# A change to a kernel

A Trainium2 kernel in Tile for eight cores. Each change is traced through the code before it is run; then its result is given, and at the end why.

## The inputs

From the reference program:

~~~python
D_MODEL = 1024
BATCH = 1
SEQ = 2048
DEPTH = 1
MLA_HEADS = 4
MLA_NOPE = 128
MLA_ROPE = 64
MLA_V = 128
Q_LORA = D_MODEL // 4
KV_LORA = D_MODEL // 8
MLA_QK = MLA_NOPE + MLA_ROPE
MLA_WIDTH = MLA_HEADS * MLA_V
DIFF_HEADS = 4
DIFF_D = 64
DIFF_V = 2 * DIFF_D
DIFF_QK_WIDTH = DIFF_HEADS * 2 * DIFF_D
DIFF_WIDTH = DIFF_HEADS * DIFF_V
MIX_WIDTH = MLA_WIDTH + DIFF_WIDTH
IN_WIDTH = Q_LORA + KV_LORA + MLA_ROPE + 2 * DIFF_QK_WIDTH + DIFF_WIDTH
SPLITS = (Q_LORA, Q_LORA + KV_LORA, Q_LORA + KV_LORA + MLA_ROPE,
          Q_LORA + KV_LORA + MLA_ROPE + DIFF_QK_WIDTH,
          Q_LORA + KV_LORA + MLA_ROPE + 2 * DIFF_QK_WIDTH)
D_FF = 4 * D_MODEL
N_BUCKETS = 32
MAX_DISTANCE = 128
ROPE_THETA = 10000.0
EPS = 1e-6
Q_BLOCK = 128
kernel_name = "hybrid_mla_diffattn_encoder_layer"
_drawn_inputs = setup_float32
def setup_float32(seed: int = 0) -> dict:
    key = jax.random.key(0)
    ks = jax.random.split(key, 24)
    f32 = jnp.float32
    def w(k, shape, fan_in):
        return jax.random.normal(k, shape, f32) * fan_in ** -0.5
    def gain(k, shape):
        return 1.0 + 0.02 * jax.random.normal(k, shape, f32)
    L = DEPTH
    return {
        "x": jax.random.normal(ks[0], (BATCH, SEQ, D_MODEL), f32),
        "attn_norm_w": gain(ks[1], (L, D_MODEL)),
        "w_in": w(ks[2], (L, D_MODEL, IN_WIDTH), D_MODEL),
        "q_a_norm_w": gain(ks[3], (L, Q_LORA)),
        "w_uq": w(ks[4], (L, Q_LORA, MLA_HEADS * MLA_QK), Q_LORA),
        "kv_a_norm_w": gain(ks[5], (L, KV_LORA)),
        "w_ukv": w(ks[6], (L, KV_LORA, MLA_HEADS * (MLA_NOPE + MLA_V)), KV_LORA),
        "mla_q_norm_w": gain(ks[7], (L, MLA_QK)),
        "mla_k_norm_w": gain(ks[8], (L, MLA_QK)),
        "diff_q_norm_w": gain(ks[9], (L, DIFF_D)),
        "diff_k_norm_w": gain(ks[10], (L, DIFF_D)),
        "lambda_q1": 0.1 * jax.random.normal(ks[11], (L, DIFF_D), f32),
        "lambda_k1": 0.1 * jax.random.normal(ks[12], (L, DIFF_D), f32),
        "lambda_q2": 0.1 * jax.random.normal(ks[13], (L, DIFF_D), f32),
        "lambda_k2": 0.1 * jax.random.normal(ks[14], (L, DIFF_D), f32),
        "diff_out_norm_w": gain(ks[15], (L, DIFF_V)),
        "w_out": w(ks[16], (L, MIX_WIDTH, D_MODEL), MIX_WIDTH),
        "mlp_norm_w": gain(ks[17], (L, D_MODEL)),
        "w_up": w(ks[18], (L, D_MODEL, D_FF), D_MODEL),
        "w_down": w(ks[19], (L, D_FF, D_MODEL), D_FF),
        "rel_bias": 0.5 * jax.random.normal(ks[20], (N_BUCKETS, DIFF_HEADS), f32),
    }
def setup_float32(seed=0):
    import zlib
    import numpy as np
    out = dict(_drawn_inputs(seed))
    spreads = {}
    factors = {'q_a_norm_w': 8.0,
     'kv_a_norm_w': 8.0,
     'mla_q_norm_w': 8.0,
     'mla_k_norm_w': 8.0,
     'diff_q_norm_w': 4.787,
     'diff_k_norm_w': 4.698,
     'lambda_k2': 2.838,
     'diff_out_norm_w': 27.606,
     'mlp_norm_w': 9.249}
    for name, (base, spread) in spreads.items():
        noise = np.random.default_rng([zlib.crc32(name.encode()), seed]).standard_normal(out[name].shape)
        drawn = base * np.exp(spread * noise) if base else spread * noise
        out[name] = __import__('jax').numpy.asarray(drawn.astype(out[name].dtype))
    for name, factor in factors.items():
        out[name] = (out[name] * factor).astype(out[name].dtype)
    return out
def setup_inputs():
    return {k: jnp.asarray(v).astype(jnp.bfloat16) for k, v in setup_float32(0).items()}
~~~

## The kernel

This version passes the check below. Parts that the changes do not touch are left out, as marked.

~~~python
import math
import ml_dtypes
import numpy as np
import concourse.bass as bass
from concourse import mybir
BF = mybir.dt.bfloat16
HF = mybir.dt.float16
F32 = mybir.dt.float32
AF = mybir.ActivationFunctionType
ALU = mybir.AluOpType
AX = mybir.AxisListType
EPS = 1e-6
ALL = [list(range(8))]
LAM_INIT = 0.2
# ... lines 15 to 20 stand in the diff
def input_shard_spec():
    return {"rel_bias": (None, ("core_a", "core_b"))}
def _bucket(rel):
    ret = np.where(rel > 0, 16, 0)
    n = np.abs(rel)
# ... lines 26 to 32 left out
def _tables():
    bf = ml_dtypes.bfloat16
    inv = np.float32(10000.0) ** (-np.arange(0, 64, 2, dtype=np.float32) / np.float32(64))
    cs = np.zeros((8, 128, 2, 2, 32), np.float32)
    mask = np.zeros((8, 64, 1024), np.float32)
    sel = np.zeros((8, 128, 2), np.float32)
# ... lines 39 to 62 left out
    oh = np.zeros((32, 512), np.float32)
    oh[_bucket(rel), np.arange(512)] = 1.0
# ... lines 65 to 73 left out
def kernel(tc, ins, outs):
    nc = tc.nc
    cs_np, mask_np, sel_np, one_np, oh_np, id_np, idh_np = _tables()
    cs_d = nc.inline_tensor(cs_np, name="c_cs")
    mask_d = nc.inline_tensor(mask_np, name="c_mask")
    sel_d = nc.inline_tensor(sel_np, name="c_sel")
    one_d = nc.inline_tensor(one_np, name="c_one")
    oh_d = nc.inline_tensor(oh_np, name="c_oh")
    idh_d = nc.inline_tensor(idh_np, name="c_idh")
    id_d = nc.inline_tensor(id_np, name="c_id")
    nc.scalar.preload_act_table_set("natural_log_exp_and_others")
    pid = nc.sync.partition_id()
    x = ins["x"][0]
    out = outs[0][0]
    def bc(ap, shape, axis):
        return ap.unsqueeze(axis).to_broadcast(shape)
    rcm = tc.sbuf_pool(name="rcv", bufs=1, side="right")
    rcv = rcm.__enter__()
    with tc.sbuf_pool(name="pers", bufs=1) as pers, tc.tile_pool(
        name="dr", bufs=1, space=bass.MemoryType.DRAM
    ) as dr:
        ident = pers.tile([128, 128], BF, name="ident")
        identh = pers.tile([128, 128], HF, name="identh")
        eps = pers.tile([128, 1], F32, name="eps")
        nln64 = pers.tile([128, 1], F32, name="nln64")
        gT = pers.tile([128, 32], F32, name="gT")
        wq = pers.tile([128, 4], F32, name="wq")
# ... lines 101 to 103 left out
        recvA = rcv.tile([128, 8, WA], HF, name="recvA")
        recvB = rcv.tile([128, 8, WB], HF, name="recvB")
        KD = [rcv.tile([128, 2, 2, 8, 64], HF, name=f"KD{m}") for m in range(2)]
        QD = [rcv.tile([128, 2, 8, 64], HF, name=f"QD{m}") for m in range(2)]
        QM = rcv.tile([128, 2, 8, 64], HF, name="QM")
        QRZ = [rcv.tile([128, 2, 8, 64], HF, name=f"QRZ{o}") for o in range(2)]
        mixT = [pers.tile([128, 2, 8, 64], HF, name=f"mixT{b}") for b in range(2)]
# ... lines 111 to 183 stand in the diff
            sA = sendA[:].rearrange("p (g h) f -> p g h f", h=2)
            sB = sendB[:].rearrange("p (g h) f -> p g h f", h=2)
            def gtile(name="gp"):
                return ps1.tile([128, 512], F32, name=name, tag="g", bufs=5)
            def ttile(name="tp"):
                return ps1.tile([128, 1024], HF, name=name, tag="t", bufs=3)
            def gains(lo, hi):
                tp = ps1.tile([128, 1024], BF, name="gtp", tag="t", bufs=3)
# ... lines 192 to 198 stand in the diff
                nc.scalar.activation(out=junk[:], in_=xt[t][:], func=AF.Square, scale=1.0 / 32, accum_out=rt[:, 0:1])
                nc.scalar.activation(out=rt[:, 0:1], in_=rt[:, 0:1], func=AF.Ln, bias=eps[:])
                nc.scalar.activation(out=rt[:, 1:2], in_=rt[:, 0:1], func=AF.Exp, scale=-0.5)
                xn = p1.tile([128, 1024], HF, name=f"xn{t}")
                nc.vector.tensor_scalar(out=xn[:], in0=xt[t][:], scalar1=rt[:, 1:2], scalar2=None, op0=ALU.mult)
                tp = ttile()
# ... lines 205 to 217 left out
            def proj(t, lo, w):
                ps = gtile()
                for k in range(8):
                    nc.tensor.matmul(
                        ps[:, :w], xT[:, k, t * 128:(t + 1) * 128], win[:, k, lo:lo + w], start=(k == 0), stop=(k == 7)
                    )
                return ps
            def dnorm(t, lo):
                ps = proj(t, lo, 512)
                sq = pw.tile([128, 512], F32, name="sq")
# ... lines 228 to 261 left out
            for t in range(2):
                ps = proj(t, 1472, 512)
                for h in range(2):
                    o = t if h == 0 else 1 - t
                    dst = sA[:, :, h, DV + o * 128:DV + o * 128 + 128]
                    src = ps[:].rearrange("p (g f) -> p g f", g=4)
                    if h == 0:
# ... lines 269 to 408 stand in the diff
            nc.vector.scalar_tensor_tensor(out=lrf[:, 3:4], in0=lrf[:, 2:3], scalar=sel[:, 0:1], in1=lrf[:, 1:2], op0=ALU.mult, op1=ALU.add)
            for m, pr in ((0, slice(64, 72)), (1, slice(0, 64))):
                nc.vector.tensor_scalar(out=KD[m][pr, 0].rearrange("p a b c -> p (a b c)"), in0=kmask[pr, :], scalar1=lrf[pr, 2:3], scalar2=8.0, op0=ALU.mult, op1=ALU.mult)
            tb = p1.tile([32, 128], BF, name="tb")
            nc.vector.tensor_copy(out=tb[:], in_=tab[:].to_broadcast([32, 128]))
            ps = gtile()
# ... lines 415 to 423 left out
            nc.vector.tensor_scalar(out=corner[:, 1, :], in0=near[:, 256:384], scalar1=sel[:, 1:2], scalar2=None, op0=ALU.mult)
            lp = p1.tile([128, 2, 64], F32, name="lp")
            nc.vector.tensor_tensor(out=lp[:], in0=lv[:, 0:4:2, :], in1=lv[:, 1:4:2, :], op=ALU.mult)
            l2 = p1.tile([128, 2], F32, name="l2")
# ... lines 428 to 448 stand in the diff
                return psa.tile([128, 1024], dt, name="tp2", tag="t", bufs=1)
            def emit_S(u, o):
                kind, t, m = u["kind"], u["t"], u["m"]
                j, blk = t % 4, t // 4
# ... lines 453 to 495 left out
            def emit_exp(u, o):
                nc.scalar.activation(
                    out=u["P"][:, o].transpose([0, 2, 1, 3]),
                    in_=u["S"][o][:].rearrange("p b (r i) -> p b r i", r=8),
                    func=AF.Exp,
                    scale=u["sc"],
# ... lines 502 to 509 stand in the diff
                    return
                n = 2 if kind == 1 else 1
                nc.vector.tensor_tensor(out=st[:, 0:n, 2], in0=st[:, 0:n, 0], in1=st[:, 0:n, 1], op=ALU.add)
                nc.vector.reciprocal(st[:, 0:n, 3], st[:, 0:n, 2])
                P = u["P"]
                rl2 = None
                if kind == 1:
# ... lines 517 to 521 left out
                    rl2 = cf[:, 1:2]
                    nc.vector.tensor_scalar(
                        out=rl2, in0=st[:, 0, 3:4], scalar1=st[:, 0, 3:4], scalar2=1.0 / 128, op0=ALU.mult, op1=ALU.mult
                    )
# ... lines 526 to 533 stand in the diff
                rv, off = (recvB, VV) if kind == 0 else (recvA, DV)
                if o == 0:
                    d["O"] = psa.tile([128, 512], F32, name="O", tag="O", bufs=1)
                O = d["O"][:, 0:128]
# ... lines 538 to 546 left out
                else:
                    sq = ap_.tile([128, 128], F32, name="osq", bufs=1)
# ... lines 549 to 554 left out
            def emit_tail():
# ... lines 556 to 559 left out
                t, kind = d["t"], d["kind"]
                j, blk = t % 4, t // 4
                tp = d["O"][:, 128:192].bitcast(HF)
                nc.tensor.transpose(tp, ob[:], identh[:])
                dst = send2[blk][:, 2 * j:2 * j + 2, kind, :]
                src = tp.rearrange("p (r i) -> p r i", r=2)
                if kind == 0:
                    nc.vector.tensor_copy(out=dst, in_=src)
                else:
                    nc.vector.tensor_scalar(out=dst, in0=src, scalar1=wq[:, 3:4], scalar2=None, op0=ALU.mult)
            def filler(eng):
# ... lines 571 to 578 stand in the diff
                    PT = ap_.tile([128, 8, 128], BF, name="PT", bufs=3)
                    flat = PT[:].rearrange("p a b -> p (a b)")
                    if eng == "v":
                        nc.vector.tensor_copy(out=flat, in_=tp[:])
# ... lines 583 to 587 left out
            def exchange(blk):
                with tc.collective(replica_groups=ALL, shared_outs=[recv2[blk][:]], sems=1, stream=f"x{blk}") as cc:
                    (sm,) = cc.sems
                    cc.remote_dma_broadcast_einops(recv2[blk][:], send2[blk][:], remote_sem=sm, rearrange="R p S k f -> S p R k f")
                    cc.wait_inc(sm, 16, acquire=[recv2[blk][:]])
# ... lines 593 to 599 stand in the diff
                    for c in range(8):
                        kind, gg = c // 4, c % 4
                        nc.tensor.matmul(ps[:, n, :], mixT[blk][:, kind, 2 * gg:2 * gg + 2, :], wo[:, c, n * 512:(n + 1) * 512], start=(c == 0), stop=(c == 7))
                nc.vector.tensor_tensor(out=x2[:], in0=ps[:].rearrange("p a b -> p (a b)"), in1=xres[blk][:], op=ALU.add)
# ... lines 604 to 608 left out
                h2 = mp.tile([128, 1024], HF, name="h2")
                nc.vector.tensor_scalar(out=h2[:], in0=x2[:], scalar1=ss[:, 1:2], scalar2=None, op0=ALU.mult)
                return h2
            def h2tr(blk, h2):
# ... lines 613 to 619 stand in the diff
            MLA = lambda t: ("m", t)
            order = [DIFF(0), DIFF(1), DIFF(2), DIFF(3), MLA(0), DIFF(4), MLA(1), DIFF(5), MLA(2), DIFF(6), MLA(3), DIFF(7), MLA(4), MLA(5), MLA(6), MLA(7)]
            units = []
            for kd, t in order:
                if kd == "d":
                    st = None
                    for m in range(2):
                        units.append({"kind": 1, "t": t, "m": m, "sc": 0.125})
# ... lines 628 to 644 stand in the diff
                            u["P0"] = units[k - 1]["P"]
                        u["st"] = cur
                        emit_S(u, 0)
                    if prev is not None:
# ... lines 649 to 653 left out
                        emit_exp(prev, 1)
                    filler("a")
                    if u is not None:
                        emit_nm(u)
# ... lines 658 to 669 stand in the diff
            acm.__exit__(None, None, None)
            rcm.__exit__(None, None, None)
            with tc.sbuf_pool(name="mlpB", bufs=1, side="right") as mb:
                NB = 32 - NA
# ... lines 674 to 676 left out
                def up(blk):
                    uT = mb.tile([128, 32, 128], BF, name=f"uT{blk}")
                    uTs[blk] = uT
                    for fc in range(4):
                        ps = stile("up")
# ... lines 682 to 688 left out
                def down(blk):
                    for n in range(2):
# ... lines 691 to 697 left out
                        with tc.collective(replica_groups=ALL, shared_outs=[ro[:]], sems=1, stream=f"o{blk}{n}") as cc:
                            (sm,) = cc.sems
                            cc.remote_dma_broadcast_einops(ro[:], osb[:], remote_sem=sm, repeat="R p f -> S p R f")
                            cc.wait_inc(sm, 16, acquire=[ro[:]])
# ... lines 702 to 704 left out
                with tc.manual_schedule(engines={ET.PE}):
                    up(0)
                    h2p = outproj(1)
                    h2tr(1, h2p)
# ... lines 709 to 711 stand in the diff
~~~

## The check

Each version is built for the chip and then run in the instruction-level simulator with its race detector on. The run must end, and the outputs must be finite and agree with the reference within bounds. A version can fail by a data race, a semaphore race, a deadlock, NaN or inf, wrong values, a read of memory that it has not written, or a refusal by the build. The simulator fills memory that was never written with NaN and refuses most reads of bytes that still belong to an earlier tile. Tile gives a tile its slot at its first write; tiles of one tag take their slots in the order in which the code first writes them, while other ready work may be reordered; a deadlock over slots is found when the kernel is built.

## Change 1, to the kernel above

~~~diff
--- before.py
+++ after.py
@@ -15,6 +15,7 @@
 WA = 640
 WB = 896
 NA = 8
+NPRE = 6
 ET = mybir.EngineType
 DK, DV, DQ = 0, 256, 512
 KN, KR, VV, QN, QR = 0, 256, 384, 640, 768
@@ -111,73 +112,77 @@
         xres = [pers.tile([128, 1024], BF, name=f"xres{b}") for b in range(2)]
         send2 = [rcv.tile([128, 8, 2, 64], HF, name=f"send2_{b}") for b in range(2)]
         recv2 = [pers.tile([128, 8, 2, 64], HF, name=f"recv2_{b}") for b in range(2)]
-        with tc.sbuf_pool(name="ph1", bufs=1) as p1, tc.sbuf_pool(name="ph1w", bufs=2) as pw, tc.psum_pool(
-            name="ps1", bufs=1
-        ) as ps1:
+        p1m = tc.sbuf_pool(name="ph1", bufs=1)
+        p1 = p1m.__enter__()
+        pwm = tc.sbuf_pool(name="ph1w", bufs=2)
+        pw = pwm.__enter__()
+        with tc.psum_pool(name="ps1", bufs=1) as ps1:
             xt = [p1.tile([128, 1024], BF, name=f"xt{t}") for t in range(2)]
+            win = p1.tile([128, 8, 1984], BF, name="win")
+            w_in = ins["w_in"][0].rearrange("(k p) f -> p k f", p=128)
+            rows = p1.tile([32, 128], BF, name="rows")
+            nc.vector.memset(rows[:], 0.0)
+            nc.scalar.dma_start(out=win[:, 0:4, 960:1472], in_=w_in[:, 0:4, 960:1472])
+            nc.scalar.dma_start(out=rows[0:8, :], in_=ins["attn_norm_w"][0].rearrange("(k p) -> k p", p=128))
+            nc.scalar.dma_start(out=identh[:], in_=idh_d[:])
+            nc.scalar.dma_start(out=ident[:], in_=id_d[:])
+            nc.scalar.dma_start(out=win[:, 4:8, 960:1472], in_=w_in[:, 4:8, 960:1472])
             for t in range(2):
                 for b in range(2):
                     nc.sync.dma_start(
                         out=xt[t][64 * b:64 * b + 64, :],
                         in_=x[bass.ds(pid * 64 + (t * 1024 + b * 512), 64), :],
                     )
-            nc.scalar.dma_start(out=ident[:], in_=id_d[:])
-            nc.scalar.dma_start(out=identh[:], in_=idh_d[:])
-            rows = p1.tile([32, 128], BF, name="rows")
-            nc.vector.memset(rows[:], 0.0)
-            nc.scalar.dma_start(out=rows[0:8, :], in_=ins["attn_norm_w"][0].rearrange("(k p) -> k p", p=128))
-            win = p1.tile([128, 8, 1984], BF, name="win")
-            w_in = ins["w_in"][0].rearrange("(k p) f -> p k f", p=128)
-            for lo, hi in ((960, 1472), (448, 960), (1472, 1984), (0, 448)):
+            for lo, hi in ((448, 960), (1472, 1984), (0, 448)):
                 nc.sync.dma_start(out=win[:, :, lo:hi], in_=w_in[:, :, lo:hi])
+            wukv = p1.tile([128, 1024], BF, name="wukv")
+            nc.sync.dma_start(out=wukv[:], in_=ins["w_ukv"][0])
             wuq = p1.tile([128, 2, 768], BF, name="wuq")
             nc.sync.dma_start(out=wuq[:], in_=ins["w_uq"][0].rearrange("(k p) f -> p k f", p=128))
-            wukv = p1.tile([128, 1024], BF, name="wukv")
-            nc.sync.dma_start(out=wukv[:], in_=ins["w_ukv"][0])
+            cs = p1.tile([128, 2, 2, 32], F32, name="cs")
+            kmask = p1.tile([128, 1024], BF, name="kmask")
+            sel = p1.tile([128, 2], F32, name="sel")
+            oh = p1.tile([32, 512], BF, name="oh")
+            tab = p1.tile([32, 1], BF, name="tab")
+            lr = p1.tile([128, 2], BF, name="lr")
+            lv = p1.tile([128, 4, 64], BF, name="lv")
+            nc.sync.dma_start(out=kmask[0:64, :], in_=mask_d[bass.ds(pid * 64, 64), :])
+            nc.sync.dma_start(out=kmask[64:72, :], in_=mask_d[bass.ds(pid * 64, 8), :])
+            nc.sync.dma_start(out=sel[:], in_=sel_d[bass.ds(pid * 128, 128), :])
+            nc.sync.dma_start(
+                out=cs[:].rearrange("p a b c -> p (a b c)"), in_=cs_d[bass.ds(pid * 128, 128), :]
+            )
+            for b in range(2):
+                for h in range(2):
+                    nc.sync.dma_start(
+                        out=xres[b][64 * h:64 * h + 64, :],
+                        in_=x[bass.ds(pid * 64 + (h * 1024 + b * 512), 64), :],
+                    )
             g = nc.gpsimd
+            for d in range(2):
+                sl = slice(64 * d, 64 * d + 64)
+                g.dma_start(out=rows[23:24, sl], in_=ins["diff_q_norm_w"][0:1, :])
+                g.dma_start(out=rows[24:25, sl], in_=ins["diff_k_norm_w"][0:1, :])
+                g.dma_start(out=rows[21:22, sl], in_=ins["mla_q_norm_w"][0:1, 128:192])
+                g.dma_start(out=rows[22:23, sl], in_=ins["mla_k_norm_w"][0:1, 128:192])
+            g.dma_start(out=rows[25:26, :], in_=ins["diff_out_norm_w"][0:1, :])
             g.dma_start(out=rows[8:16, :], in_=ins["mlp_norm_w"][0].rearrange("(k p) -> k p", p=128))
             g.dma_start(out=rows[16:18, :], in_=ins["q_a_norm_w"][0].rearrange("(k p) -> k p", p=128))
             g.dma_start(out=rows[18:19, :], in_=ins["kv_a_norm_w"][0:1, :])
             g.dma_start(out=rows[19:20, :], in_=ins["mla_q_norm_w"][0:1, 0:128])
             g.dma_start(out=rows[20:21, :], in_=ins["mla_k_norm_w"][0:1, 0:128])
-            for d in range(2):
-                sl = slice(64 * d, 64 * d + 64)
-                g.dma_start(out=rows[21:22, sl], in_=ins["mla_q_norm_w"][0:1, 128:192])
-                g.dma_start(out=rows[22:23, sl], in_=ins["mla_k_norm_w"][0:1, 128:192])
-                g.dma_start(out=rows[23:24, sl], in_=ins["diff_q_norm_w"][0:1, :])
-                g.dma_start(out=rows[24:25, sl], in_=ins["diff_k_norm_w"][0:1, :])
-            g.dma_start(out=rows[25:26, :], in_=ins["diff_out_norm_w"][0:1, :])
-            cs = p1.tile([128, 2, 2, 32], F32, name="cs")
-            nc.sync.dma_start(
-                out=cs[:].rearrange("p a b c -> p (a b c)"), in_=cs_d[bass.ds(pid * 128, 128), :]
-            )
-            kmask = p1.tile([128, 1024], BF, name="kmask")
-            nc.sync.dma_start(out=kmask[0:64, :], in_=mask_d[bass.ds(pid * 64, 64), :])
-            nc.sync.dma_start(out=kmask[64:72, :], in_=mask_d[bass.ds(pid * 64, 8), :])
-            sel = p1.tile([128, 2], F32, name="sel")
-            nc.sync.dma_start(out=sel[:], in_=sel_d[bass.ds(pid * 128, 128), :])
-            nc.scalar.dma_start(out=QD[1][0:64].rearrange("p a b c -> p (a b c)"), in_=one_d[:])
-            nc.scalar.dma_start(out=QD[0][64:72].rearrange("p a b c -> p (a b c)"), in_=one_d[0:8, :])
+            g.dma_start(out=oh[:], in_=oh_d[:])
+            g.dma_start(out=tab[:], in_=ins["rel_bias"][:, :])
+            g.dma_start(out=lr[:, 0:1], in_=ins["rel_bias"][15:16, :].to_broadcast([128, 1]))
+            g.dma_start(out=lr[:, 1:2], in_=ins["rel_bias"][31:32, :].to_broadcast([128, 1]))
+            g.dma_start(out=QD[1][0:64].rearrange("p a b c -> p (a b c)"), in_=one_d[:])
+            g.dma_start(out=QD[0][64:72].rearrange("p a b c -> p (a b c)"), in_=one_d[0:8, :])
+            for n, nm in enumerate(("lambda_q1", "lambda_k1", "lambda_q2", "lambda_k2")):
+                g.dma_start(out=lv[:, n, :], in_=ins[nm][0:1, :].to_broadcast([128, 64]))
             nc.gpsimd.memset(KD[1][0:64, 1], 0.0)
             nc.gpsimd.memset(KD[0][64:72, 1], 0.0)
             nc.gpsimd.memset(QRZ[0][64:128], 0.0)
             nc.gpsimd.memset(QRZ[1][0:64], 0.0)
-            oh = p1.tile([32, 512], BF, name="oh")
-            nc.scalar.dma_start(out=oh[:], in_=oh_d[:])
-            tab = p1.tile([32, 1], BF, name="tab")
-            nc.scalar.dma_start(out=tab[:], in_=ins["rel_bias"][:, :])
-            lr = p1.tile([128, 2], BF, name="lr")
-            nc.scalar.dma_start(out=lr[:, 0:1], in_=ins["rel_bias"][15:16, :].to_broadcast([128, 1]))
-            nc.scalar.dma_start(out=lr[:, 1:2], in_=ins["rel_bias"][31:32, :].to_broadcast([128, 1]))
-            lv = p1.tile([128, 4, 64], BF, name="lv")
-            for n, nm in enumerate(("lambda_q1", "lambda_k1", "lambda_q2", "lambda_k2")):
-                nc.scalar.dma_start(out=lv[:, n, :], in_=ins[nm][0:1, :].to_broadcast([128, 64]))
-            for b in range(2):
-                for h in range(2):
-                    nc.sync.dma_start(
-                        out=xres[b][64 * h:64 * h + 64, :],
-                        in_=x[bass.ds(pid * 64 + (h * 1024 + b * 512), 64), :],
-                    )
             nc.vector.memset(eps[:], EPS)
             sendA = p1.tile([128, 8, WA], HF, name="sendA")
             sendB = p1.tile([128, 8, WB], HF, name="sendB")
@@ -192,7 +197,7 @@
                 nc.tensor.transpose(tp[:, 0:32], rows[:, :], ident[0:32, 0:32])
                 nc.vector.tensor_copy(out=gT[:, lo:hi], in_=tp[:, lo:hi])
             gains(0, 8)
-            junk = p1.tile([128, 1024], F32, name="junk")
+            junk = p1.tile([128, 1024], BF, name="junk")
             xT = p1.tile([128, 8, 256], HF, name="xT")
             for t in range(2):
                 rt = p1.tile([128, 2], F32, name=f"r{t}")
@@ -269,140 +274,6 @@
                         nc.scalar.activation(out=dst, in_=src, func=AF.Copy)
                     else:
                         nc.vector.tensor_copy(out=dst, in_=src)
-            with tc.collective(replica_groups=ALL, shared_outs=[recvA[:]], sems=1) as cc:
-                (s,) = cc.sems
-                cc.remote_dma_broadcast_einops(recvA[:], sendA[:], remote_sem=s, rearrange="R p S f -> S p R f")
-                cc.wait_inc(s, 16, acquire=[recvA[:]])
-            for m in range(2):
-                pr = slice(64 * m, 64 * m + 64)
-                nc.gpsimd.tensor_copy(out=QD[m][pr], in_=recvA[pr, :, DQ:DQ + 128].rearrange("p r (b i) -> p b r i", b=2))
-                for o in range(2):
-                    nc.vector.tensor_copy(out=KD[m][pr, o], in_=recvA[pr, :, DK + o * 128:DK + o * 128 + 128].rearrange("p r (b i) -> p b r i", b=2))
-            ckT = p1.tile([128, 2, 384], HF, name="ckT")
-            kr32 = [p1.tile([128, 64], F32, name=f"kr32_{t}") for t in range(2)]
-            krr = [p1.tile([128, 64], F32, name=f"krr_{t}") for t in range(2)]
-            sk = [p1.tile([128, 3], F32, name=f"sk_{t}") for t in range(2)]
-            def rope(dst, src, t, n):
-                c = cs[:, t, 0, :].unsqueeze(1).unsqueeze(1).to_broadcast([128, n, 2, 32])
-                s_ = cs[:, t, 1, :].unsqueeze(1).unsqueeze(1).to_broadcast([128, n, 2, 32])
-                a = pw.tile([128, 4, 2, 32], F32, name="ropea")
-                b = pw.tile([128, 4, 2, 32], F32, name="ropeb")
-                nc.gpsimd.tensor_tensor(out=a[:, :n], in0=src, in1=c, op=ALU.mult)
-                nc.gpsimd.tensor_tensor(out=b[:, :n], in0=src, in1=s_, op=ALU.mult)
-                nc.gpsimd.tensor_tensor(out=dst[:, :, 0, :], in0=a[:, :n, 0, :], in1=b[:, :n, 1, :], op=ALU.subtract)
-                nc.gpsimd.tensor_tensor(out=dst[:, :, 1, :], in0=a[:, :n, 1, :], in1=b[:, :n, 0, :], op=ALU.add)
-            for t in range(2):
-                ps = proj(t, 0, 448)
-                st = sk[t]
-                nc.scalar.activation(out=junk[:, 0:256], in_=ps[:, 0:256], func=AF.Square, scale=1.0 / 16, accum_out=st[:, 0:1])
-                nc.scalar.activation(out=junk[:, 256:384], in_=ps[:, 256:384], func=AF.Square, scale=128.0 ** -0.5, accum_out=st[:, 1:2])
-                nc.scalar.activation(out=junk[:, 384:448], in_=ps[:, 384:448], func=AF.Square, accum_out=st[:, 2:3])
-                f = pw.tile([128, 2], F32, name="fck")
-                nc.scalar.activation(out=f[:], in_=st[:, 0:2], func=AF.Ln, bias=eps[:])
-                nc.scalar.activation(out=f[:], in_=f[:], func=AF.Exp, scale=-0.5)
-                ckn = pw.tile([128, 384], HF, name="ckn")
-                nc.vector.tensor_scalar(out=ckn[:, 0:256], in0=ps[:, 0:256], scalar1=f[:, 0:1], scalar2=None, op0=ALU.mult)
-                nc.vector.tensor_scalar(out=ckn[:, 256:384], in0=ps[:, 256:384], scalar1=f[:, 1:2], scalar2=None, op0=ALU.mult)
-                nc.vector.tensor_copy(out=kr32[t][:], in_=ps[:, 384:448])
-                rope(krr[t][:].rearrange("p (n a b) -> p n a b", n=1, a=2), kr32[t][:].rearrange("p (n a b) -> p n a b", n=1, a=2), t, 1)
-                tp = ttile()
-                for c in range(3):
-                    nc.tensor.transpose(tp[:, c * 128:(c + 1) * 128], ckn[:, c * 128:(c + 1) * 128], identh[:])
-                nc.vector.tensor_tensor(
-                    out=ckT[:, t, :].rearrange("p (c i) -> p c i", c=3),
-                    in0=tp[:, 0:384].rearrange("p (c i) -> p c i", c=3),
-                    in1=bc(gT[:, 16:19], [128, 3, 128], 2),
-                    op=ALU.mult,
-                )
-            for t in range(2):
-                knn = pw.tile([128, 512], HF, name="knn")
-                krn = pw.tile([128, 4, 2, 64], HF, name="krn")
-                ssk = pw.tile([128, 4], F32, name="ssk")
-                kps = []
-                for hp in range(2):
-                    ps = gtile()
-                    kps.append(ps)
-                    nc.tensor.matmul(ps[:], ckT[:, t, 256:384], wukv[:, hp * 512:(hp + 1) * 512], start=True, stop=True)
-                    v4 = ps[:].rearrange("p (a b) -> p a b", a=2)
-                    sq = pw.tile([128, 512], F32, name="sq")
-                    nc.scalar.activation(out=sq[:, 0:256].rearrange("p (a b) -> p a b", a=2), in_=v4[:, :, 0:128], func=AF.Square)
-                    nc.vector.tensor_reduce(out=ssk[:, 2 * hp:2 * hp + 2], in_=sq[:, 0:256].rearrange("p (a b) -> p a b", a=2), axis=AX.X, op=ALU.add)
-                    for h in range(2):
-                        o = t if h == 0 else 1 - t
-                        dst = sB[:, 2 * hp:2 * hp + 2, h, VV + o * 128:VV + o * 128 + 128]
-                        if h == 0:
-                            nc.scalar.activation(out=dst, in_=v4[:, :, 128:256], func=AF.Copy)
-                        else:
-                            nc.vector.tensor_copy(out=dst, in_=v4[:, :, 128:256])
-                nc.vector.tensor_scalar(out=ssk[:], in0=ssk[:], scalar1=sk[t][:, 2:3], scalar2=1.0 / 192, op0=ALU.add, op1=ALU.mult)
-                nc.scalar.activation(out=ssk[:], in_=ssk[:], func=AF.Ln, bias=eps[:])
-                nc.scalar.activation(out=ssk[:], in_=ssk[:], func=AF.Exp, scale=-0.5)
-                for hp in range(2):
-                    nc.vector.tensor_tensor(
-                        out=knn[:, hp * 256:(hp + 1) * 256].rearrange("p (a b) -> p a b", a=2),
-                        in0=kps[hp][:].rearrange("p (a b) -> p a b", a=2)[:, :, 0:128],
-                        in1=bc(ssk[:, 2 * hp:2 * hp + 2], [128, 2, 128], 2),
-                        op=ALU.mult,
-                    )
-                for d in range(2):
-                    nc.gpsimd.tensor_tensor(
-                        out=krn[:, :, d, :],
-                        in0=krr[t][:].unsqueeze(1).to_broadcast([128, 4, 64]),
-                        in1=bc(ssk[:], [128, 4, 64], 2),
-                        op=ALU.mult,
-                    )
-                tp = ttile()
-                for c in range(4):
-                    nc.tensor.transpose(tp[:, c * 128:(c + 1) * 128], knn[:, c * 128:(c + 1) * 128], identh[:])
-                    nc.tensor.transpose(tp[:, 512 + c * 128:512 + (c + 1) * 128], krn[:, c].rearrange("p d f -> p (d f)"), identh[:])
-                for h in range(2):
-                    o = t if h == 0 else 1 - t
-                    nc.vector.tensor_copy(out=sB[:, :, h, KN + o * 128:KN + o * 128 + 128], in_=tp[:, 0:512].rearrange("p (g f) -> p g f", g=4))
-                    pr = slice(64 * o, 64 * o + 64)
-                    nc.vector.tensor_copy(out=sB[pr, :, h, KR:KR + 128], in_=tp[pr, 512:1024].rearrange("p (g f) -> p g f", g=4))
-            for t in range(2):
-                qnn = pw.tile([128, 512], HF, name="qnn")
-                q32 = pw.tile([128, 4, 2, 32], F32, name="q32")
-                qrr = pw.tile([128, 4, 2, 2, 32], HF, name="qrr")
-                for hp in range(2):
-                    ps = gtile()
-                    for k in range(2):
-                        nc.tensor.matmul(ps[:, 0:384], ckT[:, t, k * 128:(k + 1) * 128], wuq[:, k, hp * 384:(hp + 1) * 384], start=(k == 0), stop=(k == 1))
-                    v3 = ps[:, 0:384].rearrange("p (a b) -> p a b", a=2)
-                    sq = pw.tile([128, 512], F32, name="sq")
-                    nc.scalar.activation(out=sq[:, 0:384], in_=ps[:, 0:384], func=AF.Square)
-                    ssq = pw.tile([128, 2], F32, name="ssq")
-                    nc.vector.tensor_reduce(out=ssq[:], in_=sq[:, 0:384].rearrange("p (a b) -> p a b", a=2), axis=AX.X, op=ALU.add)
-                    nc.scalar.activation(out=ssq[:], in_=ssq[:], func=AF.Ln, scale=1.0 / 192, bias=eps[:])
-                    nc.scalar.activation(out=ssq[:], in_=ssq[:], func=AF.Exp, scale=-0.5)
-                    nc.vector.tensor_tensor(
-                        out=qnn[:, hp * 256:(hp + 1) * 256].rearrange("p (a b) -> p a b", a=2),
-                        in0=v3[:, :, 0:128],
-                        in1=bc(ssq[:], [128, 2, 128], 2),
-                        op=ALU.mult,
-                    )
-                    nc.vector.tensor_tensor(
-                        out=q32[:, 2 * hp:2 * hp + 2].rearrange("p a b c -> p a (b c)"),
-                        in0=v3[:, :, 128:192],
-                        in1=bc(ssq[:], [128, 2, 64], 2),
-                        op=ALU.mult,
-                    )
-                rope(qrr[:, :, 0], q32[:], t, 4)
-                nc.gpsimd.tensor_copy(out=qrr[:, :, 1], in_=qrr[:, :, 0])
-                tp = ttile()
-                for c in range(4):
-                    nc.tensor.transpose(tp[:, c * 128:(c + 1) * 128], qnn[:, c * 128:(c + 1) * 128], identh[:])
-                    nc.tensor.transpose(tp[:, 512 + c * 128:512 + (c + 1) * 128], qrr[:, c].rearrange("p d a b -> p (d a b)"), identh[:])
-                nc.vector.tensor_scalar(out=sB[:, :, t, QN:QN + 128], in0=tp[:, 0:512].rearrange("p (g f) -> p g f", g=4), scalar1=wq[:, 0:1], scalar2=None, op0=ALU.mult)
-                nc.vector.tensor_scalar(out=sB[:, :, t, QR:QR + 128], in0=tp[:, 512:1024].rearrange("p (g f) -> p g f", g=4), scalar1=wq[:, 1:2], scalar2=None, op0=ALU.mult)
-            with tc.collective(replica_groups=ALL, shared_outs=[recvB[:]], sems=1) as cc:
-                (s,) = cc.sems
-                cc.remote_dma_broadcast_einops(recvB[:], sendB[:], remote_sem=s, rearrange="R p S f -> S p R f")
-                cc.wait_inc(s, 16, acquire=[recvB[:]])
-            nc.gpsimd.tensor_copy(out=QM[:], in_=recvB[:, :, QN:QN + 128].rearrange("p r (b i) -> p b r i", b=2))
-            for o in range(2):
-                pr = slice(64 * o, 64 * o + 64)
-                nc.gpsimd.tensor_copy(out=QRZ[o][pr], in_=recvB[pr, :, QR:QR + 128].rearrange("p r (b i) -> p b r i", b=2))
             lrf = p1.tile([128, 4], F32, name="lrf")
             nc.vector.tensor_copy(out=lrf[:, 0:2], in_=lr[:])
             nc.vector.tensor_tensor(out=lrf[:, 2:3], in0=lrf[:, 0:1], in1=lrf[:, 1:2], op=ALU.subtract)
@@ -428,21 +299,32 @@
             nc.vector.tensor_reduce(out=l2[:], in_=lp[:], axis=AX.X, op=ALU.add)
             nc.scalar.activation(out=l2[:], in_=l2[:], func=AF.Exp)
             nc.vector.tensor_scalar(out=nlam[:], in0=l2[:, 1:2], scalar1=l2[:, 0:1], scalar2=-LAM_INIT, op0=ALU.subtract, op1=ALU.add)
+            with tc.collective(replica_groups=ALL, shared_outs=[recvA[:]], sems=1, stream="xa") as cc:
+                (s,) = cc.sems
+                cc.remote_dma_broadcast_einops(recvA[:], sendA[:], remote_sem=s, rearrange="R p S f -> S p R f")
+                cc.wait_inc(s, 16, acquire=[recvA[:]])
         acm = tc.sbuf_pool(name="att", bufs=2, side="right")
         ap_ = acm.__enter__()
-        with tc.sbuf_pool(name="wts", bufs=1) as wp, tc.sbuf_pool(name="mlp", bufs=1) as mp, tc.psum_pool(
-            name="psA", bufs=1
-        ) as psa:
-            wo = wp.tile([128, 8, 1024], BF, name="wo")
-            wup = wp.tile([128, 8, 4096], BF, name="wup")
-            wdnA = wp.tile([128, NA, 1024], BF, name="wdnA")
-            nc.sync.dma_start(out=wo[:], in_=ins["w_out"][0].rearrange("(k p) f -> p k f", p=128))
-            wu_v = ins["w_up"][0].rearrange("(k p) f -> p k f", p=128)
-            for c in range(8):
-                nc.sync.dma_start(out=wup[:, :, c * 512:(c + 1) * 512], in_=wu_v[:, :, c * 512:(c + 1) * 512])
+        with tc.psum_pool(name="psA", bufs=1) as psa:
+            wp = mp = mb = None
+            wmp, mmp = tc.sbuf_pool(name="wts", bufs=1), tc.sbuf_pool(name="mlp", bufs=1)
+            def load_weights():
+                nonlocal wp, mp
+                pwm.__exit__(None, None, None)
+                p1m.__exit__(None, None, None)
+                wp = wmp.__enter__()
+                mp = mmp.__enter__()
+                wo = wp.tile([128, 8, 1024], BF, name="wo")
+                wup = wp.tile([128, 8, 4096], BF, name="wup")
+                wdnA = wp.tile([128, NA, 1024], BF, name="wdnA")
+                nc.sync.dma_start(out=wo[:], in_=ins["w_out"][0].rearrange("(k p) f -> p k f", p=128))
+                wu_v = ins["w_up"][0].rearrange("(k p) f -> p k f", p=128)
+                for c in range(8):
+                    nc.sync.dma_start(out=wup[:, :, c * 512:(c + 1) * 512], in_=wu_v[:, :, c * 512:(c + 1) * 512])
+                for c in range(NA // 4):
+                    nc.sync.dma_start(out=wdnA[:, c * 4:(c + 1) * 4, :], in_=wd_v[:, c * 4:(c + 1) * 4, :])
+                return wo, wup, wdnA
             wd_v = ins["w_down"][0].rearrange("(k p) f -> p k f", p=128)
-            for c in range(NA // 4):
-                nc.sync.dma_start(out=wdnA[:, c * 4:(c + 1) * 4, :], in_=wd_v[:, c * 4:(c + 1) * 4, :])
             def stile(name="S"):
                 return psa.tile([128, 2, 512], F32, name=name, tag="S", bufs=3)
             def ttile2(dt):
@@ -502,8 +384,164 @@
                     bias=u["mx"][:, 2:3],
                     accum_out=u["st"][:, u["m"], o:o + 1],
                 )
+            def recvA_copies():
+                for m in range(2):
+                    pr = slice(64 * m, 64 * m + 64)
+                    nc.gpsimd.tensor_copy(out=QD[m][pr], in_=recvA[pr, :, DQ:DQ + 128].rearrange("p r (b i) -> p b r i", b=2))
+                    for o in range(2):
+                        src = recvA[pr, :, DK + o * 128:DK + o * 128 + 128].rearrange("p r (b i) -> p b r i", b=2)
+                        if o == 0:
+                            nc.vector.tensor_copy(out=KD[m][pr, o], in_=src)
+                        else:
+                            nc.scalar.activation(out=KD[m][pr, o], in_=src, func=AF.Copy)
+            ckT = p1.tile([128, 2, 384], HF, name="ckT")
+            kr32 = [p1.tile([128, 64], F32, name=f"kr32_{t}") for t in range(2)]
+            krr = [p1.tile([128, 64], F32, name=f"krr_{t}") for t in range(2)]
+            sk = [p1.tile([128, 3], F32, name=f"sk_{t}") for t in range(2)]
+            tmp = {}
+            def rope(dst, src, t, n):
+                c = cs[:, t, 0, :].unsqueeze(1).unsqueeze(1).to_broadcast([128, n, 2, 32])
+                s_ = cs[:, t, 1, :].unsqueeze(1).unsqueeze(1).to_broadcast([128, n, 2, 32])
+                a = pw.tile([128, 4, 2, 32], F32, name="ropea")
+                b = pw.tile([128, 4, 2, 32], F32, name="ropeb")
+                nc.gpsimd.tensor_tensor(out=a[:, :n], in0=src, in1=c, op=ALU.mult)
+                nc.gpsimd.tensor_tensor(out=b[:, :n], in0=src, in1=s_, op=ALU.mult)
+                nc.gpsimd.tensor_tensor(out=dst[:, :, 0, :], in0=a[:, :n, 0, :], in1=b[:, :n, 1, :], op=ALU.subtract)
+                nc.gpsimd.tensor_tensor(out=dst[:, :, 1, :], in0=a[:, :n, 1, :], in1=b[:, :n, 0, :], op=ALU.add)
+            def c_a(t):
+                ps = stile("cp")[:, 0, :]
+                for k in range(8):
+                    nc.tensor.matmul(
+                        ps[:, 0:448], xT[:, k, t * 128:(t + 1) * 128], win[:, k, 0:448], start=(k == 0), stop=(k == 7)
+                    )
+                st = sk[t]
+                nc.scalar.activation(out=junk[:, 0:256], in_=ps[:, 0:256], func=AF.Square, scale=1.0 / 16, accum_out=st[:, 0:1])
+                nc.scalar.activation(out=junk[:, 256:384], in_=ps[:, 256:384], func=AF.Square, scale=128.0 ** -0.5, accum_out=st[:, 1:2])
+                nc.scalar.activation(out=junk[:, 384:448], in_=ps[:, 384:448], func=AF.Square, accum_out=st[:, 2:3])
+                f = pw.tile([128, 2], F32, name="fck")
+                nc.scalar.activation(out=f[:], in_=st[:, 0:2], func=AF.Ln, bias=eps[:])
+                nc.scalar.activation(out=f[:], in_=f[:], func=AF.Exp, scale=-0.5)
+                nc.vector.tensor_copy(out=kr32[t][:], in_=ps[:, 384:448])
+                ckn = pw.tile([128, 384], HF, name="ckn")
+                nc.vector.tensor_scalar(out=ckn[:, 0:256], in0=ps[:, 0:256], scalar1=f[:, 0:1], scalar2=None, op0=ALU.mult)
+                nc.vector.tensor_scalar(out=ckn[:, 256:384], in0=ps[:, 256:384], scalar1=f[:, 1:2], scalar2=None, op0=ALU.mult)
+                rope(krr[t][:].rearrange("p (n a b) -> p n a b", n=1, a=2), kr32[t][:].rearrange("p (n a b) -> p n a b", n=1, a=2), t, 1)
+                tmp["ckn", t] = ckn
+            def c_b(t):
+                ckn = tmp["ckn", t]
+                tp = ttile2(HF)
+                for c in range(3):
+                    nc.tensor.transpose(tp[:, c * 128:(c + 1) * 128], ckn[:, c * 128:(c + 1) * 128], identh[:])
+                nc.vector.tensor_tensor(
+                    out=ckT[:, t, :].rearrange("p (c i) -> p c i", c=3),
+                    in0=tp[:, 0:384].rearrange("p (c i) -> p c i", c=3),
+                    in1=bc(gT[:, 16:19], [128, 3, 128], 2),
+                    op=ALU.mult,
+                )
+            def kv_a(t):
+                knn = pw.tile([128, 512], HF, name="knn")
+                krn = pw.tile([128, 4, 2, 64], HF, name="krn")
+                ssk = pw.tile([128, 4], F32, name="ssk")
+                ps = stile("kvp")
+                for hp in range(2):
+                    nc.tensor.matmul(ps[:, hp, :], ckT[:, t, 256:384], wukv[:, hp * 512:(hp + 1) * 512], start=True, stop=True)
+                v4 = ps[:].rearrange("p h (a b) -> p (h a) b", a=2)
+                sq = pw.tile([128, 4, 128], F32, name="sq")
+                nc.scalar.activation(out=sq[:], in_=v4[:, :, 0:128], func=AF.Square)
+                nc.vector.tensor_reduce(out=ssk[:], in_=sq[:], axis=AX.X, op=ALU.add)
+                nc.vector.tensor_scalar(out=ssk[:], in0=ssk[:], scalar1=sk[t][:, 2:3], scalar2=1.0 / 192, op0=ALU.add, op1=ALU.mult)
+                nc.scalar.activation(out=ssk[:], in_=ssk[:], func=AF.Ln, bias=eps[:])
+                nc.scalar.activation(out=ssk[:], in_=ssk[:], func=AF.Exp, scale=-0.5)
+                for h in range(2):
+                    o = t if h == 0 else 1 - t
+                    dst = sB[:, :, h, VV + o * 128:VV + o * 128 + 128]
+                    if h == 0:
+                        nc.scalar.activation(out=dst, in_=v4[:, :, 128:256], func=AF.Copy)
+                    else:
+                        src = sB[:, :, 0, VV + t * 128:VV + t * 128 + 128]
+                        nc.gpsimd.tensor_copy(out=dst, in_=src)
+                nc.vector.tensor_tensor(
+                    out=knn[:].rearrange("p (a b) -> p a b", a=4), in0=v4[:, :, 0:128], in1=bc(ssk[:], [128, 4, 128], 2), op=ALU.mult
+                )
+                for d in range(2):
+                    nc.gpsimd.tensor_tensor(
+                        out=krn[:, :, d, :],
+                        in0=krr[t][:].unsqueeze(1).to_broadcast([128, 4, 64]),
+                        in1=bc(ssk[:], [128, 4, 64], 2),
+                        op=ALU.mult,
+                    )
+                tmp["kn", t] = (knn, krn)
+            def kv_b(t):
+                knn, krn = tmp["kn", t]
+                tp = ttile2(HF)
+                for c in range(4):
+                    nc.tensor.transpose(tp[:, c * 128:(c + 1) * 128], knn[:, c * 128:(c + 1) * 128], identh[:])
+                for c in range(4):
+                    nc.tensor.transpose(tp[:, 512 + c * 128:512 + (c + 1) * 128], krn[:, c].rearrange("p d f -> p (d f)"), identh[:])
+                for h in range(2):
+                    o = t if h == 0 else 1 - t
+                    dst = sB[:, :, h, KN + o * 128:KN + o * 128 + 128]
+                    src = tp[:, 0:512].rearrange("p (g f) -> p g f", g=4)
+                    if h == 0:
+                        nc.vector.tensor_copy(out=dst, in_=src)
+                    else:
+                        nc.gpsimd.tensor_copy(out=dst, in_=sB[:, :, 0, KN + t * 128:KN + t * 128 + 128])
+                    pr = slice(64 * o, 64 * o + 64)
+                    nc.scalar.activation(out=sB[pr, :, h, KR:KR + 128], in_=tp[pr, 512:1024].rearrange("p (g f) -> p g f", g=4), func=AF.Copy)
+            def q_a(t):
+                qnn = pw.tile([128, 512], HF, name="qnn")
+                q32 = pw.tile([128, 4, 2, 32], F32, name="q32")
+                qrr = pw.tile([128, 4, 2, 2, 32], HF, name="qrr")
+                ps = stile("qp")
+                for hp in range(2):
+                    for k in range(2):
+                        nc.tensor.matmul(ps[:, hp, 0:384], ckT[:, t, k * 128:(k + 1) * 128], wuq[:, k, hp * 384:(hp + 1) * 384], start=(k == 0), stop=(k == 1))
+                sq = pw.tile([128, 2, 384], F32, name="sqq", bufs=1)
+                nc.scalar.activation(out=sq[:], in_=ps[:, :, 0:384], func=AF.Square)
+                ssq = pw.tile([128, 4], F32, name="ssq")
+                nc.vector.tensor_reduce(out=ssq[:], in_=sq[:].rearrange("p h (a b) -> p (h a) b", a=2), axis=AX.X, op=ALU.add)
+                nc.scalar.activation(out=ssq[:], in_=ssq[:], func=AF.Ln, scale=1.0 / 192, bias=eps[:])
+                nc.scalar.activation(out=ssq[:], in_=ssq[:], func=AF.Exp, scale=-0.5)
+                for hp in range(2):
+                    v3 = ps[:, hp, 0:384].rearrange("p (a b) -> p a b", a=2)
+                    nc.vector.tensor_tensor(
+                        out=q32[:, 2 * hp:2 * hp + 2].rearrange("p a b c -> p a (b c)"),
+                        in0=v3[:, :, 128:192],
+                        in1=bc(ssq[:, 2 * hp:2 * hp + 2], [128, 2, 64], 2),
+                        op=ALU.mult,
+                    )
+                    nc.vector.tensor_tensor(
+                        out=qnn[:, hp * 256:(hp + 1) * 256].rearrange("p (a b) -> p a b", a=2),
+                        in0=v3[:, :, 0:128],
+                        in1=bc(ssq[:, 2 * hp:2 * hp + 2], [128, 2, 128], 2),
+                        op=ALU.mult,
+                    )
+                rope(qrr[:, :, 0], q32[:], t, 4)
+                nc.gpsimd.tensor_copy(out=qrr[:, :, 1], in_=qrr[:, :, 0])
+                tmp["q", t] = (qnn, qrr)
+            def q_b(t):
+                qnn, qrr = tmp["q", t]
+                tp = ttile2(HF)
+                for c in range(4):
+                    nc.tensor.transpose(tp[:, c * 128:(c + 1) * 128], qnn[:, c * 128:(c + 1) * 128], identh[:])
+                for c in range(4):
+                    nc.tensor.transpose(tp[:, 512 + c * 128:512 + (c + 1) * 128], qrr[:, c].rearrange("p d a b -> p (d a b)"), identh[:])
+                nc.vector.tensor_scalar(out=sB[:, :, t, QN:QN + 128], in0=tp[:, 0:512].rearrange("p (g f) -> p g f", g=4), scalar1=wq[:, 0:1], scalar2=None, op0=ALU.mult)
+                nc.scalar.activation(out=sB[:, :, t, QR:QR + 128], in_=tp[:, 512:1024].rearrange("p (g f) -> p g f", g=4), func=AF.Copy, scale=wq[:, 1:2])
+            def xb():
+                with tc.collective(replica_groups=ALL, shared_outs=[recvB[:]], sems=1, stream="xb") as cc:
+                    (sm,) = cc.sems
+                    cc.remote_dma_broadcast_einops(recvB[:], sendB[:], remote_sem=sm, rearrange="R p S f -> S p R f")
+                    cc.wait_inc(sm, 16, acquire=[recvB[:]])
+            def xb2():
+                nc.gpsimd.tensor_copy(out=QM[:], in_=recvB[:, :, QN:QN + 128].rearrange("p r (b i) -> p b r i", b=2))
+                for o in range(2):
+                    pr = slice(64 * o, 64 * o + 64)
+                    nc.gpsimd.tensor_copy(out=QRZ[o][pr], in_=recvB[pr, :, QR:QR + 128].rearrange("p r (b i) -> p b r i", b=2))
+            btasks = [lambda f=f, t=t: f(t) for f, t in ((c_a, 0), (c_a, 1), (c_b, 0), (c_b, 1), (kv_a, 0), (q_a, 0), (kv_b, 0), (q_b, 0), (kv_a, 1), (q_a, 1), (kv_b, 1), (q_b, 1))]
+            btasks += [xb, lambda: None, lambda: None, xb2]
             pvq = []
-            late = []
+            step = {"k": 0}
             def emit_post(u):
                 st, kind = u["st"], u["kind"]
                 if kind == 1 and u["m"] == 0:
@@ -526,8 +564,8 @@
                     for o in range(2):
                         nc.gpsimd.tensor_tensor(out=P[:, o], in0=P[:, o], in1=u["P0"][:, o], op=ALU.add)
                 d = {"P": P, "t": u["t"], "kind": kind, "rl": st[:, 0, 3:4], "rl2": rl2}
-                pvq.append((d, 0))
-                pvq.append((d, 1))
+                pvq.append((d, 0, step["k"] + (2 if kind else 1)))
+                pvq.append((d, 1, step["k"] + (2 if kind else 1)))
             state = {"av": None, "tail": None, "n": 0}
             def emit_av(d, o, PT):
                 kind = d["kind"]
@@ -571,8 +609,8 @@
                 prev = state["av"]
                 state["av"] = None
                 emit_tail()
-                if pvq:
-                    d, o = pvq.pop(0)
+                if pvq and pvq[0][2] <= step["k"]:
+                    d, o, _ = pvq.pop(0)
                     tp = ttile2(BF)
                     for rr in range(8):
                         nc.tensor.transpose(tp[:, rr * 128:(rr + 1) * 128], d["P"][:, o, rr].rearrange("p b i -> p (b i)"), ident[:])
@@ -593,7 +631,7 @@
                 nc.gpsimd.tensor_copy(out=mixT[blk][:], in_=recv2[blk][:].transpose([0, 2, 1, 3]))
             x2s, h2Ts, uTs = {}, {}, {}
             def outproj(blk):
-                x2 = mp.tile([128, 1024], F32, name=f"x2_{blk}")
+                x2 = (mp if blk == 0 else mb).tile([128, 1024], F32, name=f"x2_{blk}")
                 x2s[blk] = x2
                 ps = stile("op")
                 for n in range(2):
@@ -613,7 +651,7 @@
                 tp = ttile2(HF)
                 for k in range(8):
                     nc.tensor.transpose(tp[:, k * 128:(k + 1) * 128], h2[:, k * 128:(k + 1) * 128], identh[:])
-                h2T = mp.tile([128, 8, 128], HF, name=f"h2T{blk}")
+                h2T = (mp if blk == 0 else mb).tile([128, 8, 128], HF, name=f"h2T{blk}")
                 nc.vector.tensor_tensor(out=h2T[:], in0=tp[:].rearrange("p (k c) -> p k c", k=8), in1=bc(gT[:, 8:16], [128, 8, 128], 2), op=ALU.mult)
                 h2Ts[blk] = h2T
             DIFF = lambda t: ("d", t)
@@ -628,17 +666,20 @@
                 else:
                     units.append({"kind": 0, "t": t, "m": 0, "sc": 192.0 ** -0.5})
             with tc.manual_schedule(engines={ET.PE, ET.DVE, ET.Activation, ET.Pool}):
+                for _ in range(NPRE):
+                    btasks.pop(0)()
+                recvA_copies()
                 prev = None
                 cur = None
-                xdone = 0
                 h2p = None
                 for k in range(len(units) + 3):
+                    step["k"] = k
                     u = units[k] if k < len(units) else None
                     if u is not None:
                         kind, m = u["kind"], u["m"]
                         u["S"] = []
                         u["mx"] = ap_.tile([128, 4], F32, name="mx", bufs=4)
-                        u["P"] = ap_.tile([128, 2, 8, 2, 64], BF, name=f"P{kind}{m}")
+                        u["P"] = ap_.tile([128, 2, 8, 2, 64], BF, name=f"P{kind}{m}", bufs=3 if (m or kind == 0) else 2)
                         if m == 0:
                             cur = ap_.tile([128, 2, 4], F32, name="st", bufs=6)
                         else:
@@ -658,12 +699,17 @@
                     if prev is not None:
                         emit_post(prev)
                     prev = u
-                    if k == 20:
+                    if btasks:
+                        btasks.pop(0)()
+                        if not btasks:
+                            wo, wup, wdnA = load_weights()
+                    if k == 21:
                         exchange(0)
-                    if k == 23:
+                    if k == 24:
                         h2p = outproj(0)
-                    if k == 24:
+                    if k == 25:
                         h2tr(0, h2p)
+                step["k"] = 99
                 while pvq or state["av"] or state["tail"]:
                     filler("a")
                 exchange(1)
@@ -709,3 +755,5 @@
                     up(1)
                     down(0)
                     down(1)
+            mmp.__exit__(None, None, None)
+            wmp.__exit__(None, None, None)
~~~

### Trace

1. The hunks, in the diff's order.
   - `NPRE = 6` is a new constant.
   - Pools `ph1` and `ph1w` are opened by hand. Input DMAs are reordered and partly moved from the scalar queue to the gpsimd queue (rows, oh, tab, lr, lv, QD ones).
   - `junk` goes from F32 to BF.
   - The whole block with both exchanges, the KD/QD copies, the ckT/kv/q work and the QM/QRZ copies leaves phase 1. Exchange A returns at the end of phase 1 with `stream="xa"`.
   - Weight loading becomes `load_weights()`, which closes `ph1w` and `ph1` and then opens `wts` and `mlp`.
   - The moved work returns as `recvA_copies`, `c_a`, `c_b`, `kv_a`, `kv_b`, `q_a`, `q_b`, `xb`, `xb2`. It uses PSUM tags S (3 bufs) and t (1 buf) and is queued in `btasks`.
   - `pvq` entries gain a ready step, and `filler` tests it.
   - `x2` and `h2T` of block 1 move to `mb`. P tiles get 2 or 3 bufs.
   - The main loop pops one task per trip, calls `load_weights` after the last one, and shifts exchange, outproj and h2tr by one step. Two pool exits are added at the end.

2. Input DMAs. `rows` is cleared by the vector memset before the DMAs into it, and all row DMAs are printed before `gains(0, 8)`. Rows 8 to 25 are all still loaded, and only their order changes. `ident`, `identh`, `win` columns 960:1472 (two halves, k 0:4 and 4:8), 448:960, 1472:1984 and 0:448 cover 0:1984. The ones in QD are written on disjoint partitions from the later `QD[m][pr]` copies: QD[1] 0:64 and QD[0] 64:72 against QD[1] 64:128 and QD[0] 0:64. QD[0] gets ones only on 64:72, as KD[0] uses only 64:72 for the mask. Nothing is lost.

3. Is `junk` in BF a low-precision accumulation? The sums go to `accum_out=rt[:, 0:1]` and `st[:, ...]`, which are F32 tiles; `junk` is only the discarded elementwise output. This closes.

4. PSUM space in `psA`. S is [128, 2, 512] F32, 4096 bytes, two banks, times 3 = 6 banks. t is 2048 bytes, one bank. O is one bank. The total is 8 of 8, unchanged. `c_a` writes 448 columns of half 0. `kv_a` writes each `hp` into its own bank with start and stop both true, and `q_a` 384 columns per bank with start on k=0. The Trainium skill's PSUM page limits a matmul output to one bank and clears the bank's bits at the first matmul; each group has its own bank here. This closes.

5. Engine legality of the new operands. The gpsimd copies in `kv_a` and `kv_b` for h = 1 read `sB[:, :, 0, ...]`, which is SBUF, not PSUM. `recvA_copies` reads `recvA`, SBUF. The scalar copies read PSUM `tp` and write SBUF. For t=0, h=0 the value goes to o=0, and h=1 to o=1 from the h=0 columns at t*128 = 0. For t=1, h=0 goes to o=1, and h=1 to o=0 from columns at 128. The sources are written just before. This closes.

6. Can the S slots cycle for ever? At the end of trip k, unit k's two S tiles may be live until their exps in trip k+1. The third slot is the one `kv_a(1)` or `q_a(1)` takes. Their readers (Square, Copy, multiplies) are issued in that same call, before `emit_S(u, 0)` of trip k+1, so the slot frees without depending on a later instruction. Tag t has one slot, and each new `_b` task writes and reads it inside one call. This closes.

7. Pool lifetimes. `load_weights` closes `ph1w` and then `ph1`, last opened first, and opens `wts`, `mlp`. The att pool is on the right side. `wp = mp = mb = None` precedes the nonlocal, and `wd_v` is assigned before the call. `wo` is used first by `outproj(0)` at k=24, after the call. This closes.

8. The task schedule, counted by hand. `btasks` has 12 compute tasks plus `xb, None, None, xb2`, so 16. The pre-loop pops 6: c_a0, c_a1, c_b0, c_b1, kv_a0, q_a0. That leaves 10, one per trip at the trip's end:
   - k=0 kv_b0, k=1 q_b0, k=2 kv_a1, k=3 q_a1, k=4 kv_b1, k=5 q_b1
   - k=6 xb, k=7 empty, k=8 empty, k=9 xb2 and `load_weights`

   `sB` is complete by q_b1 at k=5, so exchange B at k=6 sends written data.

9. The units, counted by hand. `order = [DIFF(0), DIFF(1), DIFF(2), DIFF(3), MLA(0), DIFF(4), ...]`. A DIFF appends two units (`for m in range(2)`) and an MLA one. DIFF 0 to 3 take units 0 to 7, so MLA(0) is unit 8 and DIFF(4) is units 9 and 10. Trip k does `u = units[k]` and `emit_S(u, 0)` near its top.

10. Does MLA(0) see QM and QRZ written? Trip 8 calls `emit_S(u, 0)` for MLA(0). The copies
    `nc.gpsimd.tensor_copy(out=QM[:], in_=recvB[...])` and `nc.gpsimd.tensor_copy(out=QRZ[o][pr], ...)`
    are in `xb2`, traced only at the end of trip 9. Before, they stood in phase 1, ahead of every unit. The other printed writes touch only QRZ: the memsets of `QRZ[0][64:128]` and `QRZ[1][0:64]`. So before trip 9 all of QM is unwritten, as are `QRZ[0][0:64]` and `QRZ[1][64:128]`.

11. Could something save the order? Tile takes dependencies from the traced order, so a write traced after a read becomes write-after-read: xb2 would wait for the scores, not the reverse. PE and Pool are also under `manual_schedule`. The body of `emit_S` for kind 0 is left out. But QM and QRZ are the MLA query tiles, no printed line reads them, and the scores are what `emit_S` writes into `u["S"]` for `emit_exp`. recvB itself is safe, with xb traced at k=6. The next MLA, MLA(1), is unit 11 and comes after xb2, so just MLA(0) is early, by one trip plus a few calls.

12. Remaining places. P with 3 bufs for m=1 and kind 0 covers the later pops at k+1 or k+2. The end loop sets `step["k"] = 99`, so every `pvq` entry passes the test. `exchange(0)` at k=21 follows MLA(3), unit 17 (MLA(1) 11, MLA(2) 14), post at 18, ready at 19. No second fault is visible.

13. Weighing. The certain fault on every schedule is MLA(0)'s score matmul at k=8 reading QM before xb2 at k=9 writes it. The tile has no earlier contents, so the first symptom forecast is a read of unwritten memory. NaN in the scores, or a refusal by the builder over a tile with no write yet, are lesser alternatives.

Verdict before the run: it reads memory that it has not written, or goes out of bounds (chance of passing: 4 in 100).

### Result

The version read memory that it had not written, or went out of bounds.

~~~text
concourse.bass_interp.WorkerFailure: Worker process crashed during simulation: 1 (exit code 1), 2 (exit code 1), 3 (exit code 1), 4 (exit code 1), 5 (exit code 1), 6 (exit code 1), 7 (exit code 1), 8 (exit code 1)
Worker 1 raised RuntimeError: Attempt to read data for sbuf tensor QM_120 (id: 20) accessed memory that's uninitialized
(The other workers' errors are in this exception's `raised`, and on stderr.)
~~~

## Trying a fix

Step 10 found this fault: `QM_120` is the tile `QM`, which trip 8 reads before `xb2` fills it in trip 9. `xb2` must be traced by trip 7. `NPRE = 8` supplies that and mends `QRZ`, filled in the same task, without changing the unit order.

~~~diff
--- before.py
+++ after.py
@@ -16,5 +16,5 @@
 WB = 896
 NA = 8
-NPRE = 6
+NPRE = 8
 ET = mybir.EngineType
 DK, DV, DQ = 0, 256, 512
~~~

Eight of the 16 tasks run before the loop, so the other eight take trips 0 to 7: `xb` falls in trip 4, and `xb2` with `load_weights` in trip 7, before MLA(0) in trip 8. `kv_b(0)` and `q_b(0)` move ahead of `recvA_copies` with their inputs already traced; each frees its `t` slot itself. Space totals stay the same. The remaining risk is a later fault hidden by the first, such as exchange timing around trip 21. Chance of passing: 85 in 100.

The patched version passed the check.

The run confirms that tracing `xb2` in trip 7 is enough; the patched version was not run on a chip. This cures the fault: the copies into `QM` and `QRZ` again precede MLA(0). It gives up a small part of the change, since `kv_b(0)` and `q_b(0)` now run before the loop instead of in its first two trips. That `QRZ` was read early rests on the left-out body of `emit_S`; the message names `QM` alone. No further place shows the slip.

## Why change 1 failed

The deciding rule comes from the code and the message: a matmul's read of a tile traced before any write of it has no writer to wait for, and the simulator refuses it. The kernel before the change had the copies in phase 1, ahead of every unit. Once they come first again, their own read of `recvB` is covered by `acquire`.

On a chip (not run) no semaphore would hold the matmul for that data. It would read leftover SBUF bytes as queries and give wrong MLA(0) results.

The trace in hindsight. The forecast was right. Steps 8 to 10 decided it, and their counts hold.

Step 1 is false where it lists "partly moved from the scalar queue to the gpsimd queue (rows, oh, tab, lr, lv, QD ones)". The `rows` DMAs did not change queue: `rows[0:8, :]` is on `nc.scalar` in both versions and the others on `g` in both. The remaining names in that list did move. Step 1 is also false where it says that all the moved work is queued in `btasks`: `recvA_copies()` is called directly, after the tasks that run before the loop.

Step 5 is false in "The scalar copies read PSUM `tp`" as a statement about all of them: the scalar copy in `kv_a` reads `v4`, a view of the PSUM tile `ps`, and the one in `recvA_copies` reads `recvA` in SBUF. Both are legal operands, so its conclusion stands.

Step 10 partly rests on the left-out body of `emit_S`; the message confirms the QM read. Step 6's slot argument and step 12's pop timing rest on left-out loop lines too. The patched version passes, which settles those for its own schedule. The trace named no second fault, and none showed.

To carry over. When setup work becomes a queue drained one entry per loop trip, count the trip at which each producer is emitted, empty spacer entries included, and compare it with the first unit that reads the product.
